# A change to a kernel

A Trainium2 kernel in raw Bass. Each change is traced through the code before it is run; then its result is given, and at the end why.

## The inputs

From the reference program:

~~~python
D_MODEL = 2048
BATCH = 1
SEQ = 512
DEPTH = 2
DEC_BATCH = 8
DEC_SEQ = 8
PAST_LEN = 1024
PAGE_SIZE = 128
N_A_LAYERS = DEPTH // 2
N_B_LAYERS = DEPTH - N_A_LAYERS
D_CONV = D_MODEL
CONV_WIDTH = 3
N_HEADS = 16
Q_LORA_RANK = 512
KV_LORA_RANK = 512
QK_NOPE_DIM = 128
QK_ROPE_DIM = 64
V_HEAD_DIM = 128
D_ATTN = N_HEADS * V_HEAD_DIM
SOFTMAX_SCALE = (QK_NOPE_DIM + QK_ROPE_DIM) ** -0.5
ROPE_THETA = 10000.0
RMS_EPS = 1e-6
Q_BLOCK = 128
kernel_name = "yoco_shortconv_mla_step"
_drawn_inputs = setup_inputs
def setup_inputs(seed: int = 0) -> dict:
    key = jax.random.key(seed)
    ks = jax.random.split(key, 26)
    f32 = jnp.float32
    n_pages = PAST_LEN // PAGE_SIZE
    n_used = DEC_BATCH * n_pages
    n_pool = n_used + max(1, n_used // 4)
    nrm = lambda k, shape, s: jax.random.normal(k, shape, f32) * s
    page_table = jax.random.permutation(ks[0], n_pool)[:n_used].reshape(DEC_BATCH, n_pages).astype(jnp.int32)
    return {
        'x_prompt': nrm(ks[1], (BATCH, SEQ, D_MODEL), 1.0),
        'x_sample': nrm(ks[2], (DEC_BATCH, DEC_SEQ, D_MODEL), 1.0),
        'state_conv': nrm(ks[3], (N_A_LAYERS, DEC_BATCH, CONV_WIDTH - 1, D_CONV), 1.0),
        'cache_ckv': nrm(ks[4], (n_pool, PAGE_SIZE, KV_LORA_RANK), 1.0),
        'cache_kpe': nrm(ks[5], (n_pool, PAGE_SIZE, QK_ROPE_DIM), 1.0),
        'page_table': page_table,
        'c_prompt': nrm(ks[6], (BATCH, D_MODEL), 1.0),
        'c_sample': nrm(ks[7], (DEC_BATCH, D_MODEL), 1.0),
        'w_ada': nrm(ks[8], (DEPTH, D_MODEL, 3 * D_MODEL), 0.5 * D_MODEL ** -0.5),
        'b_ada': nrm(ks[9], (DEPTH, 3 * D_MODEL), 0.02),
        'g_pre': 1.0 + nrm(ks[10], (DEPTH, D_MODEL), 0.02),
        'g_post': 1.0 + nrm(ks[11], (DEPTH, D_MODEL), 0.02),
        'conv_w_in': nrm(ks[12], (N_A_LAYERS, D_MODEL, 4 * D_CONV), D_MODEL ** -0.5),
        'conv_w': nrm(ks[13], (N_A_LAYERS, CONV_WIDTH, D_CONV), CONV_WIDTH ** -0.5),
        'conv_w_out': nrm(ks[14], (N_A_LAYERS, D_CONV, D_MODEL), D_CONV ** -0.5),
        'kv_g_in': 1.0 + nrm(ks[15], (D_MODEL,), 0.02),
        'kv_w_down': nrm(ks[16], (D_MODEL, KV_LORA_RANK + QK_ROPE_DIM), D_MODEL ** -0.5),
        'kv_g_latent': 1.0 + nrm(ks[17], (KV_LORA_RANK,), 0.02),
        'kv_w_up': nrm(ks[18], (KV_LORA_RANK, N_HEADS, QK_NOPE_DIM + V_HEAD_DIM), KV_LORA_RANK ** -0.5),
        'mla_w_in': nrm(ks[19], (N_B_LAYERS, D_MODEL, Q_LORA_RANK + D_ATTN), D_MODEL ** -0.5),
        'mla_g_q': 1.0 + nrm(ks[20], (N_B_LAYERS, Q_LORA_RANK), 0.02),
        'mla_w_uq': nrm(ks[21], (N_B_LAYERS, Q_LORA_RANK, N_HEADS * (QK_NOPE_DIM + QK_ROPE_DIM)), Q_LORA_RANK ** -0.5),
        'mla_w_out': nrm(ks[22], (N_B_LAYERS, D_ATTN, D_MODEL), D_ATTN ** -0.5),
    }
def setup_inputs(seed=0):
    import zlib
    import numpy as np
    out = dict(_drawn_inputs(seed))
    spreads = {}
    factors = {'g_post': 7.071, 'kv_g_in': 2.749, 'kv_g_latent': 2.977, 'mla_g_q': 8.0}
    for name, (base, spread) in spreads.items():
        noise = np.random.default_rng([zlib.crc32(name.encode()), seed]).standard_normal(out[name].shape)
        drawn = base * np.exp(spread * noise) if base else spread * noise
        out[name] = __import__('jax').numpy.asarray(drawn.astype(out[name].dtype))
    for name, factor in factors.items():
        out[name] = (out[name] * factor).astype(out[name].dtype)
    return out
~~~

## The kernel

This version passes the check below. Parts that the changes do not touch are left out, as marked.

~~~python
from contextlib import ExitStack
import numpy as np
import concourse.bass as bass
from concourse import mybir
F32 = mybir.dt.float32
F32R = mybir.dt.float32r
I32 = mybir.dt.int32
ALU = mybir.AluOpType
ACT = mybir.ActivationFunctionType
AX = mybir.AxisListType
P = 128
D = 2048
KT = D // P
TP = 512
NB, NS = 8, 8
TS = NB * NS
T = TP + TS
HALF = T // 2
H = 16
# ... lines 20 to 29 left out
NEG = -1e30
G = 4
QT = TP // P
# ... lines 33 to 42 stand in the diff
AT4 = 4
RG = 32
ADA0 = 2 * KT // AT4
HG = 4
W_THREE = KT // 2
W_PRE = KT // 2
# ... lines 49 to 51 left out
W_KV = W_PAIR + PROD * (PAIRS - 1)
S_KV = W_PRE + 4 * (UNITS + PAIRS)
RAW_TURNS = W_PRE // 2 + UNITS + 2 + PAIRS - 1
PART_TURNS = 16 * (W_PRE // 2)
# ... lines 56 to 61 left out
W_GRP = W_MLA + 2 * (CT + H) + H // G
W_OUT = W_GRP + 6 * (H // G)
# ... lines 64 to 80 left out
class Chunk:
    def __init__(self, c, k=0, i=None):
        self.c, self.k, self.i = c, k, i
    def __add__(self, d):
        return Chunk(self.c + d, self.k, self.i)
    def at(self, d=0):
        return self.c + d if self.i is None else self.i * self.k + (self.c + d)
    @property
    def slot(self):
        return self.c % 2
    def turns(self):
        first = self.c // 2 + 1 if self.c < W_PRE else (self.c - W_KV) // 2 + (RAW_TURNS + 1)
        return first if self.i is None else self.i * (self.k // 2) + first
    def src(self):
        return self.at() if self.c < W_PRE else self.at(S_KV - W_KV)
def build(nc, wstream, adastream, x_in, small_in, cos_in, sin_in, pages, ptab, wk_in, wv_in,
          y_out, cst_out, ckv_out, kpe_out, rope_park, y_park):
    with ExitStack() as ctx:
# ... lines 99 to 130 left out
        BH, BL = (at(f"b12_{n}", xo + i * HK * HALF, [P, HK, HALF], F32R) for i, n in enumerate(("hi", "lo")))
        WR = at("w_raw", place(2 * CH), [P, 2, CH])
        WH = at("w_hi", place(2 * CH), [P, 2, CH], F32R)
        WL = at("w_lo", place(2 * CH), [P, 2, CH], F32R)
        po = place(2 * KT * T)
        OH = at("operand_hi", po, [P, KT * T], F32R)
        OL = at("operand_lo", po + KT * T, [P, KT * T], F32R)
# ... lines 138 to 143 left out
        QLAT = at("q_lat", po + 14336, [P, CT, NB, P])
# ... lines 145 to 180 left out
        UP = at("u_prompt", uo, [P, TP + 2])
# ... lines 182 to 195 left out
        RA11, RA12 = WR[:, 0, :], WR[:, 1, :]
        ZS = [at(f"silu_z{a}", ro + a * HALF, [P, HALF]) for a in range(2)]
        def piece(name, k, low):
            return at(name, po + low * KT * T + k * T + HALF, [P, HALF])
        P1, P5, C12, C22 = ([piece(f"{n}_{u}", k, u == "v") for u in "vu"]
                            for k, n in enumerate(("p1", "p5", "c12", "c22")))
        C21 = [piece(f"c21_{u}", 4 + i, 1) for i, u in enumerate("vu")]
        Y = [piece(f"y{a}", 6 + a, 1) for a in range(2)]
        C11 = [piece(f"c11_{u}", 4 + i, 0) for i, u in enumerate("vu")]
        ADA_THIRD = at("ada_third", po + 4 * T, [P, 4, T])[:, :, HALF:HALF + 2 * P]
        ADA6 = [ADA_RING[:, j, :] for j in range(2)] + [ADA_FIRST[:, j, :] for j in range(4)] + [RA22, RS1]
        ring_slot = [c % 8 if c < FIRST8 else (c - FIRST8) % RING for c in range(8 * ADA0)]
        ring_turn = [ring_slot[:c + 1].count(ring_slot[c]) for c in range(8 * ADA0)]
# ... lines 209 to 216 left out
        PS = ctx.enter_context(nc.psum_tensor("ps", [P, 8, 512], F32))
# ... lines 218 to 227 left out
        def wait(eng, s, value):
            if not isinstance(value, int) or value > 0:
                eng.wait_ge(s, value)
        def summed(n, which):
            return n * 4 + (1, 3, 2, 4)[which - 1]
# ... lines 233 to 241 stand in the diff
        def pair_unit(y, q):
            n = UNITS - 1 + q + y * (PAIRS - 1)
            return n, (q + 1) % 2, n - 2 if q > 1 else UNITS - 1 + y * (PAIRS - 1)
        def pair_raw(y, q, slot):
            return 16 * (RAW_BEFORE[y][slot] + q)
# ... lines 247 to 254 left out
        raw_landed = [sem(f"raw_landed{i}") for i in range(2)]
        w_hi_ready, w_lo_ready, w_used = sem("w_hi_ready"), sem("w_lo_ready"), sem("w_used")
# ... lines 257 to 261 left out
        part_sums, part_copied, part_evac = sem("part_sums"), sem("part_copied"), sem("part_evac")
        t_raw, t_hi, t_lo, pre_copied = (sem(n) for n in ("t_raw", "t_hi", "t_lo", "pre_copied"))
# ... lines 264 to 271 left out
        u_done, z_ready, gate_done = sem("u_done"), sem("z_ready"), sem("gate_done")
# ... lines 273 to 309 left out
        def load_pages(eng, b, dst, lo, hi, landed, used, per=0):
# ... lines 311 to 317 left out
        def _(sp):
            def load_w(n, width=CH):
                if n.i is not None or n.c >= 2:
                    sp.wait_ge(w_lo_ready, n.at(-1))
                src = wstream[bass.ds(n.src(), 1), :, 0:width].rearrange("a p n -> p (a n)")
                sp.dma_start(WR[:, n.slot, 0:width], src).then_inc(raw_landed[n.slot], 16)
            def load_ada(blk, j, dst, landed):
                src = adastream[bass.ds(blk, 1), bass.ds(j, 1), :, :].rearrange("a b p n -> p (a b n)")
                sp.dma_start(dst, src).then_inc(landed, 16)
            sp.dma_start(SM[:, :], small_in).then_inc(small_landed, 16)
            for q in range(4):
                w = KT * T // 4
                sp.dma_start(X[:, q * w:(q + 1) * w], x_in[:, q * w:(q + 1) * w]).then_inc(x_landed[q], 16)
# ... lines 331 to 338 stand in the diff
                    slot = ring_slot[c]
                    if ring_turn[c] > 1:
# ... lines 341 to 347 stand in the diff
                    sp.wait_ge(ada_used, FIRST8)
                    load_part(0, 3, RS1[:, :], a21_landed)
                    load_part(0, 3, RA22[:, :], a22_landed)
            for part, dst, landed in ((0, RA11, raw_landed[0]), (1, RA12, raw_landed[1])):
                sp.wait_ge(w_lo_ready, W_PRE - 1 + part)
                load_part(0, part, dst, landed)
            def load_mod(m, j):
                sp.wait_ge(ada_used, m * 8 + (8 * ADA0 - 2 + (j if j > 2 else (1, 2, 0)[j])))
                blk = m * 2 + (2 * ADA0 + j // 4)
                src = adastream[bass.ds(blk, 1), bass.ds(j % 4, 1), :, :].rearrange("a b p n -> p (a b n)")
                dst = ADA6[j % 3][:, :]
                if j % 3 == 2:
                    if isinstance(m, int) and m == 0:
                        sp.wait_ge(w_used, W_PRE)
                    src, dst = src.rearrange("p (k n) -> p k n", k=4), ADA_THIRD
                sp.dma_start(dst, src).then_inc(ada_landed[j % 3], 16)
            def park_y(m):
# ... lines 365 to 393 stand in the diff
            for q, idx in enumerate((1, 2, 4)):
                for j in ((3, 4, 5), (), (6, 7))[q]:
                    load_mod(m, j)
                if q == 0:
                    sp.wait_ge(y_parked, 32 * m)
                if q == 2:
                    sp.wait_ge(part_sums, summed(UNITS - 1, 4))
                    load_part(UNITS, 0, WR[:, 0, :], raw_landed[0])
                sp.wait_ge(w_used, operand(m, 0, idx).at(1))
                sp.dma_start(B1[:, 4 * q * T:4 * (q + 1) * T], y_park[:, 4 * q * T:4 * (q + 1) * T]).then_inc(x_landed[q], 16)
            sp.wait_ge(w_lo_ready, operand(m, 0, 5).at(1))
# ... lines 405 to 407 left out
            sp.wait_ge(w_lo_ready, operand(m, 0, 6).at(1))
# ... lines 409 to 411 left out
            for i, (unit, part) in enumerate(((UNITS, 1), (UNITS, 3), (UNITS + 1, 0), (UNITS + 1, 1))):
                sp.wait_ge(w_lo_ready, W_PLAIN + i + 1)
# ... lines 414 to 417 left out
            sp.wait_ge(gate_done, KT)
            sp.dma_start(cst_out, CST[:, :]).then_inc(stored, 16)
            def load_pair(y, q, part, dst, landed):
                sp.dma_start(dst, wstream[S_PAIRS[y] + 4 * q + part, :, :]).then_inc(landed, 16)
# ... lines 422 to 431 left out
            def b1_back(first, end):
                c = slice(first * T, end * T)
                sp.dma_start(B1[:, c], y_park[:, c]).then_inc(x_landed[first // 4], 16)
            def pair_loads(y, q):
                n = pair_unit(y, q)[0]
                if q < PAIRS - 1:
# ... lines 438 to 441 left out
                    sp.wait_ge(w_lo_ready, pair_operand(y, q, 4).at(1))
                    load_pair(y, q + 1, 2, RA21[:, :], a21_landed)
                    sp.wait_ge(w_lo_ready, pair_operand(y, q, 5).at(1))
                    load_pair(y, q + 1, 1, RA12, raw_landed[1])
                    park_pair(y, q - 1)
                    sp.wait_ge(w_lo_ready, pair_operand(y, q, 6).at(1))
# ... lines 448 to 450 left out
            for g, idx in enumerate((1, 2)):
                sp.wait_ge(w_used, pair_operand(0, PAIRS - 1, idx).at(1))
# ... lines 453 to 513 left out
            def group_loads(g, n, last):
                for k in range(6):
                    load_w(n + k)
                if last:
                    sp.wait_ge(tables_landed, 48)
                    sp.wait_ge(w_used, W_OUT)
# ... lines 520 to 545 left out
            load_pair(1, 1, 2, RA21[:, :], a21_landed)
            load_pair(1, 1, 3, RS1[:, :], a21_landed)
# ... lines 548 to 557 stand in the diff
            sp.dma_start(YA[:, :], y_park[:, 8 * T:11 * T]).then_inc(x_landed[2], 16)
            sp.dma_start(YM[:, :], y_park[:, 11 * T:12 * T]).then_inc(x_landed[2], 16)
            for g, idx in enumerate((1, 2)):
                sp.wait_ge(w_used, pair_operand(1, PAIRS - 1, idx).at(1))
# ... lines 562 to 573 left out
        def _(pool):
            def rest(n, width=CH):
                pool.wait_ge(w_hi_ready, n.at(1))
# ... lines 577 to 584 stand in the diff
                rest(Chunk(W_KV + 2, 2, i))
                rest(Chunk(W_KV + 3, 2, i))
            rest(Chunk(W_OUT + 1))
# ... lines 588 to 605 left out
        def _(pe):
            def tile(n, p, ready=None, each=None, hi=OH, lo=OL, kts=KT, cols=P, split=2):
                per = kts // split
                last = None
                for q in range(split):
# ... lines 611 to 623 left out
                    pe.wait_ge(w_lo_ready, c.at(1))
# ... lines 625 to 631 left out
            def three_tiles(n, i, ready, each=None):
                for w in (WH, WL):
                    pe.wait_ge(w_hi_ready if w is WH else w_lo_ready, n.at(1))
# ... lines 635 to 648 left out
            def ada_chunk(j, slot, turns, bank, third=False):
                pe.wait_ge(ada_landed[slot], turns * 16)
                for kk in range(2):
                    k = 2 * j + kk
                    for g in range(4):
                        c = 512 * kk + P * g
                        w = ADA_THIRD[:, c // 256, c % 256:c % 256 + P] if third else ADA6[slot][:, c:c + P]
# ... lines 656 to 676 stand in the diff
                for k in range(HK):
                    for x in (hi, lo):
                        pe.matmul(PS[:, bank, 0:HALF], WH[:, c.slot, k * P:(k + 1) * P], x(k),
                                  start=(first and k == 0 and x is hi), stop=False, skip_group_check=True)
                pe.wait_ge(w_lo_ready, c.at(1))
                for k in range(HK):
                    done = pe.matmul(PS[:, bank, 0:HALF], WL[:, c.slot, k * P:(k + 1) * P], hi(k),
                                     start=False, stop=(last and k == HK - 1), skip_group_check=True)
                done.then_inc(w_used, 1)
            def block(kh, a):
                return [lambda k, x=x: x[:, (k + HK * kh) * T + a * HALF:(k + HK * kh) * T + (a + 1) * HALF] for x in (OH, OL)]
            def mixed(kind, kh, a):
                return [lambda k: TH[:, kind, k, :], lambda k: TL[:, k + HK * kh, a, :]]
# ... lines 690 to 696 stand in the diff
                        if j == 0:
# ... lines 698 to 717 stand in the diff
                modulation(2)
                pe.wait_ge(part_copied, copied_to(n, "p1"))
                product(operand(m, u, 3), *B21, a, False, True)
                modulation(3)
                pe.wait_ge(part_evac, evacuated(n, "u2"))
                pe.wait_ge(t_hi, 4)
                pe.wait_ge(t_lo, 5)
                product(operand(m, u, 4), *T_3, b, False, False)
                modulation(4)
                pe.wait_ge(part_copied, copied_to(n, "p5"))
                product(operand(m, u, 5), *B22, c, False, True)
                modulation(5)
                pe.wait_ge(part_evac, evacuated(n, "u3"))
                pe.wait_ge(t_hi, 5)
                pe.wait_ge(t_lo, 6)
                product(operand(m, u, 6), *T_4, b, False, True)
                modulation(6)
# ... lines 735 to 760 left out
            pe.sem_inc(pv_done, BEGUN)
# ... lines 762 to 765 left out
            pe.wait_ge(var_ready, 1)
            for i in range(ADA0):
# ... lines 768 to 782 stand in the diff
            def plain_part(c, banks, blocks, first, split, ready):
                pe.wait_ge(w_hi_ready, c.at(1))
                for (hi, lo), bank, halves_ready in zip(blocks, banks, ready):
# ... lines 786 to 791 left out
                pe.wait_ge(w_lo_ready, c.at(1))
# ... lines 793 to 797 left out
            pe.wait_ge(u_done, KT)
            pe.wait_ge(part_evac, evacuated(UNITS - 2, "c21"))
# ... lines 800 to 812 left out
            def pair_products(y, q):
                n, u, before = pair_unit(y, q)
                a, b, c = (0, 1, 2) if u else (3, 4, 5)
                if q == 1:
                    if y == 0:
                        pe.wait_ge(z_ready, KT)
# ... lines 819 to 824 left out
                pe.wait_ge(part_evac, evacuated(before, "c12"))
# ... lines 826 to 828 left out
                pe.wait_ge(part_evac, evacuated(before, "c21"))
# ... lines 830 to 834 left out
                pe.wait_ge(part_evac, evacuated(n, "u2"))
# ... lines 836 to 840 left out
                pe.wait_ge(part_evac, evacuated(n, "u3"))
# ... lines 842 to 1108 left out
        def _(act):
            def round_w(n, width=CH):
                if n.i is not None or n.c >= 2:
                    act.wait_ge(w_used, n.at(-1))
                act.wait_ge(raw_landed[n.slot], n.turns() * 16)
                act.activation(WH[:, n.slot, 0:width], WR[:, n.slot, 0:width], ACT.Copy).then_inc(w_hi_ready, 1)
# ... lines 1115 to 1121 left out
            for s in (*co["evac"], *wo["evac"], *qa_evac, *z1_evac):
                act.sem_inc(s, BEGUN)
            act.wait_ge(small_landed, 16)
            act.activation(small("c"), small("c"), ACT.Silu).then_inc(silu_c, 1)
# ... lines 1126 to 1132 left out
            def split_high(kh, a, h, done):
                lo = h * (HK // 2)
                dst = part_block(OH, kh, a, lo, HK // 2) if (kh, a) != (0, 1) else BH[:, lo:lo + HK // 2, :]
                act.activation(dst, part_block(B1, kh, a, lo, HK // 2), ACT.Copy).then_inc(done, 1)
            def y_high(kh, a, h):
                group = 2 * kh + h
                act.wait_ge(x_landed[group], 32)
                if group == 3:
                    act.wait_ge(gate_done, KT)
                act.wait_ge(w_used, operand(KT - 1, 0, ((0, 4), (3, 5))[kh][a]).at(1))
                split_high(kh, a, h, y_hi)
            def round_plain(i):
                c = Chunk(W_PLAIN + i)
                act.wait_ge(w_used, c.at(-1))
                act.wait_ge(raw_landed[i % 2], PART_TURNS + 16 * (UNITS + 1 + i // 2))
                act.activation(WH[:, c.slot, :], WR[:, i % 2, :], ACT.Copy).then_inc(w_hi_ready, 1)
            def blocks(kh, a, lo=0, n=HK):
                return X[:, :].rearrange("p (k a n) -> p k a n", a=2, n=HALF)[:, HK * kh + lo:HK * kh + lo + n, a, :]
            def mixed_hi(kind, kh, a, raw, lo=0, n=HK):
                act.wait_ge(t_raw, raw)
                act.activation(TH[:, kind, lo:lo + n, :], blocks(kh, a, lo, n), ACT.Copy).then_inc(t_hi, 1)
            def round_part(c, raw, ready, count):
                act.wait_ge(ready, count)
# ... lines 1156 to 1162 stand in the diff
                if i == 5:
# ... lines 1164 to 1183 stand in the diff
                act.activation(P1[v][:, :], PS[:, a, 0:HALF], ACT.Copy).then_inc(part_copied, 1)
                if first:
                    act.wait_ge(ada_used, 8 * ADA0)
                    mixed_hi(2, 0, 1, 5)
                round_part(operand(m, u, 3), RA12, raw_landed[1], n * 16 + (PART_TURNS + 16))
                act.wait_ge(w_used, operand(m, u, 1).at(1))
                wait(act, part_evac, evacuated(n - 2, "c22"))
# ... lines 1191 to 1196 stand in the diff
                    y_high(0, 0, 0)
                round_part(operand(m, u, 6), RA22[:, :], a22_landed, n * 16 + (A21_TURNS + 16))
                if last:
                    y_high(0, 0, 1)
                if not last:
# ... lines 1202 to 1213 stand in the diff
            unit(KT - 1, 0, last=True)
            y_high(0, 1, 0)
# ... lines 1216 to 1225 left out
            def mixed_out(kind, kh, a, raw):
                act.wait_ge(t_raw, raw)
                act.activation(TH2[:, kind, :, :], part_block(B1, kh, a), ACT.Copy).then_inc(t_hi, 1)
# ... lines 1229 to 1238 left out
            def pair_square(y, q, j, a):
                n = pair_unit(y, q)[0]
                if q == 0:
                    act.wait_ge(w_used, (W_PLAIN, W_OUT)[y] + 3 + j)
                elif j == 0:
                    act.wait_ge(w_used, pair_operand(y, q, 3).at(1))
                    act.wait_ge(part_evac, evacuated(n, "c12"))
                else:
                    act.wait_ge(part_evac, evacuated(n, "c21" if a == 0 else "c22"))
                act.wait_ge((co, wo)[y]["sq_used"][j], q + BEGUN)
                return act.activation(SQ[j][:, a * HALF:(a + 1) * HALF], pair_sources(y, q)[j][a], ACT.Square)
            def pair_scale(y, q, j):
                v = pair_unit(y, q)[1]
                src, dst = pair_sources(y, q)[j], ((C11, C12), (C21, C22))[j]
                n = TP - HALF
                if q == 0:
                    act.wait_ge(gain_ready, y + 1)
                    act.wait_ge(u_done, KT)
# ... lines 1257 to 1364 left out
            def gate_tiles(i, n, between=None):
                for j in range(2):
# ... lines 1367 to 1370 left out
                    dst = B1[:, i * (2 * T) + j * T:i * (2 * T) + (j + 1) * T]
# ... lines 1372 to 1485 left out
        def _(dve):
            steps = [0, None]
            def step(ins):
# ... lines 1489 to 1492 left out
                else:
                    i, per, first = steps[1]
                    dve.wait_ge(dve_step, (i - first) * per + steps[0] if first else i * per + steps[0])
# ... lines 1496 to 1505 left out
            def rstd(k, n, reg):
                r = RS[(reg - 1) % 2]
                dve.wait_ge(stat_done, k)
                dve.tensor_scalar(halves(r[:, :]), PS[:, 6:8, 0:HALF], 1.0 / n, EPS, ALU.mult, ALU.add).then_inc(var_ready, 1)
# ... lines 1510 to 1515 left out
            def mod_turn(n, bank):
                dve.wait_ge(ada_used, n * 8)
                dve.transpose(TURN[:, :, :].rearrange("p a n -> p (a n)"), PS[:, bank, 0:P]).then_inc(ada_turned, 1)
# ... lines 1519 to 1533 left out
            def rest(k, hi_done, n, ready):
                dve.wait_ge(hi_done, n)
                c = slice(k * T, (k + 1) * T)
                dve.tensor_tensor(OL[:, c], B1[:, c], OH[:, c].bitcast(F32), ALU.subtract).then_inc(ready, 1)
# ... lines 1538 to 1543 stand in the diff
            def mix(out, x, y, lo, n):
                dve.tensor_tensor(blocks(X, *out, lo, n), blocks(X, *x, lo, n), blocks(X, *y, lo, n), ALU.subtract).then_inc(t_raw, 1)
                raws[0] += 1
# ... lines 1547 to 1562 left out
            def part_lo(c, raw):
                dve.wait_ge(w_hi_ready, c.at(1))
                dve.tensor_tensor(WL[:, c.slot, :], raw, WH[:, c.slot, :].bitcast(F32), ALU.subtract).then_inc(w_lo_ready, 1)
# ... lines 1566 to 1568 left out
            for q in range(4):
                dve.wait_ge(x_landed[q], 16)
# ... lines 1571 to 1577 stand in the diff
                dve.wait_ge(mod_done, i + 1)
                scale_table(KT + 2 * i, ("gpre", 2 * i), 1.0, 2 * i, 2)
                for k in (2 * i, 2 * i + 1):
                    h = X[:, k * T:(k + 1) * T]
                    step(dve.tensor_tensor(h, h, R0[:, :], ALU.mult))
                    modulate(h, k, 0, h_raw)
                for k in (2 * i, 2 * i + 1):
                    c = slice(k * T, (k + 1) * T)
                    dve.wait_ge(h_hi, k + 1)
                    dve.tensor_tensor(OL[:, c], X[:, c], OH[:, c].bitcast(F32), ALU.subtract).then_inc(h_ready, 1)
# ... lines 1588 to 1593 left out
                if i == 6:
                    mixed_lo(1, 1, 1, 2, 4, 0)
# ... lines 1596 to 1609 stand in the diff
            def conv_state(m):
                copy(CST[:, bass.ds(m * 18, 2)], UP[:, TP:TP + 2])
                copy(CST[:, bass.ds(m * 18 + 2, 16)].rearrange("p (b t) -> p b t", b=NB), US[:, :, NS:NS + 2])
            def conv_tap(m, k):
                cs = toks(ACC[:, TP:T])
                w = SM[:, bass.ds(m * 3 + (_C["cw"][0] + k), 1)]
                if k == 0:
                    dve.tensor_scalar(ACC[:, 0:TP], UP[:, 0:TP], w, None, ALU.mult)
                    step(dve.tensor_scalar(cs, US[:, :, 0:NS], w, None, ALU.mult))
                else:
                    dve.scalar_tensor_tensor(out=ACC[:, 0:TP], in0=UP[:, k:k + TP], scalar=w, in1=ACC[:, 0:TP],
                                             op0=ALU.mult, op1=ALU.add)
                    step(dve.scalar_tensor_tensor(out=cs, in0=US[:, :, k:k + NS], scalar=w, in1=cs,
                                                  op0=ALU.mult, op1=ALU.add))
            def gate(m, a):
                g, o, y = (C21, C22)[a][0], ACC[:, a * HALF:(a + 1) * HALF], Y[a][:, :]
                if a == 0:
                    dve.wait_ge(z_ready, m + 1)
                    if not isinstance(m, int) or m < KT - 1:
                        wait(dve, y_parked, m * 32)
                if isinstance(m, int) and m == KT - 1:
                    dve.wait_ge(w_used, operand(m, 0, 6).at(1))
                    y = B1[:, m * T + a * HALF:m * T + (a + 1) * HALF]
                step(dve.tensor_tensor(o, o, g[:, :], ALU.mult))
                last = dve.tensor_tensor(y, o, ZS[a][:, :], ALU.mult)
                if a:
                    last.then_inc(gate_done, 1)
            def modulation(m):
                dve.wait_ge(mod_done, m + ADA0)
                mod_turn(m + (ADA0 + 1), 6)
                o = _C["bada"][0]
                mod_bias(m + (ADA0 + 1), MOD[:, bass.ds(m * AT4 + 2 * KT, AT4), :],
                         SM[:, bass.ds(m * AT4 + (2 * KT + o), AT4)].unsqueeze(2).broadcast_to([P, AT4, NM]))
# ... lines 1643 to 1649 left out
            def split_low(kh, a, h, rounded, done):
                dve.wait_ge(*rounded)
                lo = h * (HK // 2)
                hi, dst = ((part_block(t, kh, a, lo, HK // 2) for t in (OH, OL)) if (kh, a) != (0, 1)
                           else (t[:, lo:lo + HK // 2, :] for t in (BH, BL)))
                dve.tensor_tensor(dst, part_block(B1, kh, a, lo, HK // 2), hi.bitcast(F32), ALU.subtract).then_inc(done, 1)
# ... lines 1656 to 1658 left out
                dve.wait_ge(t_raw, raws[0])
            def mix_first(y):
# ... lines 1661 to 1667 stand in the diff
                    mixed_lo(1, 1, 1, 3, 7, HK // 2)
                part_sum(RA21[:, :], RA11, RA21[:, :], ALU.subtract, (raw_landed[0], n * 16 + (PART_TURNS + 16)), (part_sums, summed(n, 1)))
                part_sum(RA11, RS1[:, :], RA11, ALU.subtract, (part_sums, summed(n, 3)), (w_lo_ready, operand(m, u, 1).at(1)))
                part_lo(operand(m, u, 2), RA11)
                consume(1)
                part_lo(operand(m, u, 3), RA12)
                part_sum(RA12, RA12, RA11, ALU.subtract, (part_sums, summed(n, 2)), (w_lo_ready, operand(m, u, 3).at(1)))
                if first:
                    mixed_lo(2, 0, 1, 4, 7, 0, HK)
                consume(2)
# ... lines 1678 to 1684 stand in the diff
                    mixed_lo(3, 1, 0, 5, 7, 0, HK)
                consume(3)
                part_lo(operand(m, u, 5), RA12)
# ... lines 1688 to 1691 left out
                dve.tensor_tensor(C22[v][:, :], PS[:, b, 0:HALF], P1[v][:, :], ALU.add).then_inc(part_evac, 1)
# ... lines 1693 to 1697 left out
                dve.wait_ge(part_evac, evacuated(n, "u3"))
                dve.wait_ge(part_copied, copied_to(n, "p5"))
                dve.tensor_tensor(C22[v][:, :], C22[v][:, :], P5[v][:, :], ALU.add).then_inc(part_evac, 1)
                dve.wait_ge(w_used, operand(m, u, 5).at(1))
                dve.tensor_tensor(C12[v][:, :], PS[:, c, 0:HALF], C12[v][:, :], ALU.add).then_inc(part_evac, 1)
# ... lines 1703 to 1709 left out
                dve.tensor_tensor(C21[v][:, :], PS[:, b, 0:HALF], P1[v][:, :], ALU.add).then_inc(part_evac, 1)
                dve.wait_ge(part_evac, evacuated(n, "c21"))
            def from_first(m):
                def consume(slot):
                    if slot == 1:
                        conv_inputs(m)
                    elif slot == 2:
                        conv_state(m)
                        conv_tap(m, 0)
                    elif slot == 3:
                        conv_tap(m, 1)
                    else:
                        conv_tap(m, 2)
                return consume
            def from_second(m):
                def consume(slot):
# ... lines 1726 to 1738 stand in the diff
            gate(KT - 1, 1)
            dve.wait_ge(gate_done, KT)
            part_lo(Chunk(W_PLAIN + 1), WR[:, 1, :])
# ... lines 1742 to 1749 left out
            dve.sem_inc(gain_ready, 1)
# ... lines 1751 to 1777 left out
            def pair_samples(y, q, j):
                dve.wait_ge((co, wo)[y]["evac"][j], q + 1 + BEGUN)
                b = toks((C12, C22)[j][pair_unit(y, q)[1]][:, TP - HALF:HALF])
                dve.tensor_tensor(b, b, AT[:, 2 * q + j, 1:NM].unsqueeze(2).broadcast_to([P, NB, NS]), ALU.mult).then_inc((co, wo)[y]["scaled"][j], 1)
            def pair_sums(y, q):
# ... lines 1783 to 1796 left out
                if q == 1:
                    if y == 0:
                        dve.wait_ge(z_ready, KT)
                else:
                    dve.wait_ge(y_parked, pairs_parked(y, q - 1))
                dve.tensor_tensor(C12[v][:, :], PS[:, b, 0:HALF], P1[v][:, :], ALU.add).then_inc(part_evac, 1)
# ... lines 1803 to 1957 left out
            def group(g):
# ... lines 1959 to 1978 left out
                def sample_query(j):
                    dve.wait_ge(qlat_done, g * G + (j + 1))
                    dst = QLAT[:, :, :, bass.ds(g * (G * NS) + j * NS, NS)]
# ... lines 1982 to 2102 left out
            dve.sem_inc(gain_ready, 1)
# ... lines 2104 to 2129 left out
def kernel(x_prompt, x_sample, state_conv, cache_ckv, cache_kpe, page_table, c_prompt, c_sample,
# ... lines 2131 to 2142 left out
    def chunks(w, kts, cols):
        k, n = w.shape
        a = w.reshape(k // (kts * P), kts, P, n // cols, cols).transpose(3, 0, 2, 1, 4)
        return a.reshape(-1, P, kts * cols)
    def padded(w, tiles):
        a = chunks(w, 2, tiles * P)
        return np.concatenate([a, np.zeros(a.shape[:2] + (CH - a.shape[2],), a.dtype)], axis=2)
    x = np.concatenate([x_prompt[0].T, x_sample.reshape(TS, D).T], axis=1)
    w_in = conv_w_in[0].reshape(D, 4, KT, P)[:, [1, 2, 3, 0]].transpose(0, 2, 1, 3).reshape(D, -1)
# ... lines 2152 to 2160 left out
    mla, turned = chunks(mla_w_in[0], 8, P), chunks(rope, CT, 256)
    before = W_MIX - W_MLA
    mixed = [mla[:before]]
    for g in range(H // G):
        mixed += [mla[before + 4 * g:before + 4 * g + 4], turned[g:g + 1]]
# ... lines 2166 to 2172 stand in the diff
    assert wstream.shape[0] == S_PAIRS[1] + 4 * PAIRS
    ada = np.concatenate([w_ada[0], w_ada[1]], axis=1)
# ... lines 2175 to 2187 left out
        np.eye(P, dtype=np.float32), np.ones((P, P), np.float32), mask, mask8], axis=1)
# ... lines 2189 to 2221 left out
~~~

## The check

Each version is built for the chip and then run in the instruction-level simulator with its race detector on. The run must end, and the outputs must be finite and agree with the reference within bounds. A version can fail by a data race, a semaphore race, a deadlock, NaN or inf, wrong values, a read of memory that it has not written, or a refusal by the build. The simulator fills memory that was never written with NaN and refuses most reads of bytes that still belong to an earlier tile.

## Change 1, to the kernel above

~~~diff
--- before.py
+++ after.py
@@ -33,10 +33,9 @@
 SO_BEGUN = G
 CH = 1024
 CH3 = 2 * 3 * P
-CH2 = 2 * 2 * P
 HK = KT // 2
 PROD = 7
-UNITS = 2 * KT - 1
+UNITS = 2 * KT - 2
 RING = 6
 FIRST8 = 40
 NM = NB + 1
@@ -233,9 +232,11 @@
         def copied_to(n, which):
             return n * 2 + {"p1": 1, "p5": 2}[which]
         def evacuated(n, which):
-            return n * 5 + {"u2": 1, "u3": 2, "c22": 3, "c12": 4, "c21": 5}[which]
+            return (n + 1) * 5 + {"u2": 1, "u3": 2, "c22": 3, "c12": 4, "c21": 5}[which]
+        def unit_number(m, u):
+            return 2 * m + u - 1
         def operand(m, u, idx):
-            c = W_PRE + PROD * u + idx
+            c = W_PRE + PROD * (u - 1) + idx
             return Chunk(c + 2 * PROD * m) if isinstance(m, int) else Chunk(c, 2 * PROD, m)
         def pair_operand(y, q, idx):
             return Chunk((W_PAIR, W_PAIR2)[y] + PROD * (q - 1) + idx)
@@ -331,8 +332,8 @@
             sp.dma_start(PTB[:, :], ptab).then_inc(tables_landed, 16)
             def load_part(unit, part, dst, landed):
                 sp.dma_start(dst, wstream[bass.ds(unit * 4 + (W_PRE + part), 1), :, :].rearrange("a p n -> p (a n)")).then_inc(landed, 16)
-            load_w(Chunk(0), CH2)
-            load_w(Chunk(1), CH2)
+            load_w(Chunk(0))
+            load_w(Chunk(1))
             for i in range(ADA0):
                 for j in range(8):
                     c = 8 * i + j
@@ -341,7 +342,7 @@
                         sp.wait_ge(ada_used, max(d for d in range(c) if ring_slot[d] == slot) + 1)
                     load_ada(2 * i + j // 4, j % 4, ADA6[slot][:, :], ada_landed[slot])
                 if 1 <= i < W_PRE - 1:
-                    load_w(Chunk(i + 1), CH2)
+                    load_w(Chunk(i + 1))
                 if i == 5:
                     sp.wait_ge(var_ready, 1)
                     load_part(0, 2, RA21[:, :], a21_landed)
@@ -365,29 +366,34 @@
                 sp.wait_ge(gate_done, m + 1)
                 for a in range(2):
                     sp.dma_start(y_park[:, bass.ds(m * T + a * HALF, HALF)], Y[a][:, :]).then_inc(y_parked, 16)
-            def unit_loads(m, u):
-                unit = 2 * m + u
+            def unit_loads(m, u, first=False):
+                unit = unit_number(m, u)
                 for j in (() if u else (3, 4, 5)):
                     load_mod(m, j)
                 sp.wait_ge(part_sums, summed(unit, 2))
                 load_part(unit + 1, 3, RS1[:, :], a21_landed)
                 sp.wait_ge(part_sums, summed(unit, 4))
                 load_part(unit + 1, 0, RA11, raw_landed[0])
+                for j in (3, 4, 5) if first else ():
+                    load_mod(m, j)
                 sp.wait_ge(w_lo_ready, operand(m, u, 4).at(1))
                 load_part(unit + 1, 2, RA21[:, :], a21_landed)
                 sp.wait_ge(w_lo_ready, operand(m, u, 5).at(1))
                 load_part(unit + 1, 1, RA12, raw_landed[1])
-                for j in (0, 1, 2) if u else (6, 7):
-                    load_mod(m + u, j)
+                for j in (0, 1, 2) if u and not first else (6, 7):
+                    load_mod(m if first else m + u, j)
                 sp.wait_ge(w_lo_ready, operand(m, u, 6).at(1))
                 load_part(unit + 1, 3, RA22[:, :], a22_landed)
+                for j in (0, 1, 2) if first else ():
+                    load_mod(m + 1, j)
             for j in range(3):
                 load_mod(0, j)
             def conv_loads(m):
                 unit_loads(m, 0)
                 unit_loads(m, 1)
                 park_y(m)
-            conv_loads(0)
+            unit_loads(0, 1, True)
+            park_y(0)
             with sp.Fori(1, KT - 1) as m:
                 conv_loads(m)
             m = KT - 1
@@ -548,10 +554,9 @@
             load_pair(1, 1, 3, RA22[:, :], a22_landed)
             load_w(Chunk(W_OUT + 2))
             load_w(Chunk(W_OUT + 3))
-            sp.wait_ge(w_lo_ready, W_OUT + 3)
-            load_pair(1, 1, 1, RA12, raw_landed[1])
-            sp.wait_ge(w_lo_ready, W_OUT + 4)
-            load_pair(1, 1, 0, RA11, raw_landed[0])
+            for n in (W_OUT + 2, W_OUT + 3):
+                sp.wait_ge(w_lo_ready, n + 1)
+                load_pair(1, 1, n % 2, WR[:, n % 2, :], raw_landed[n % 2])
             for q in range(1, PAIRS):
                 pair_loads(1, q)
             sp.wait_ge(y_parked, pairs_parked(1, PAIRS - 2))
@@ -577,8 +582,8 @@
                 pool.tensor_tensor(WL[:, n.slot, 0:width], WR[:, n.slot, 0:width], WH[:, n.slot, 0:width].bitcast(F32),
                                    ALU.subtract).then_inc(w_lo_ready, 1)
             with pool.Fori(0, W_PRE // 2) as i:
-                rest(Chunk(0, 2, i), CH2)
-                rest(Chunk(1, 2, i), CH2)
+                rest(Chunk(0, 2, i))
+                rest(Chunk(1, 2, i))
             pool.wait_ge(w_lo_ready, W_KV + 2)
             assert (W_PAIR2 - W_KV) % 2
             with pool.Fori(0, (W_PAIR2 - W_KV) // 2 - 2) as i:
@@ -656,21 +661,25 @@
                         last = pe.matmul(PS[32 * g:32 * g + 32, bank, 0:P], small("c", 32 * k, 32), w,
                                          start=(k == 0), stop=(k == KT - 1), skip_group_check=True)
                 last.then_inc(ada_used, 1)
-            def two_tiles(n, i):
+            def four_tiles(n, i):
+                def parts(t):
+                    if t < 2:
+                        return [(PS[:, bank, 0:HALF], slice(a * HALF, (a + 1) * HALF)) for a, bank in enumerate(((5, 1), (2, 7))[t])]
+                    return [(PS[:, t + 1, 0:TP], slice(0, TP)), (PS[:, (5, 7)[t - 2], HALF:HALF + TS], slice(TP, T))]
                 for w in (WH, WL):
                     pe.wait_ge(w_hi_ready if w is WH else w_lo_ready, n.at(1))
                     for kk in range(2):
                         k = 2 * i + kk
                         if w is WH:
                             pe.wait_ge(h_ready, k + 1)
-                        for t in range(2):
-                            for a in range(2):
-                                bank = 2 * t + a if t + a < 2 else 7
+                        for t in range(4):
+                            for out, tokens in parts(t):
+                                clears = t < 2 or tokens.start == 0
                                 for x in (OH, OL) if w is WH else (OH,):
-                                    last = pe.matmul(PS[:, bank, 0:HALF], w[:, n.slot, (2 * kk + t) * P:(2 * kk + t + 1) * P],
-                                                     x[:, k * T + a * HALF:k * T + (a + 1) * HALF],
-                                                     start=(w is WH and k == 0 and x is OH),
-                                                     stop=(w is WL and k == KT - 1))
+                                    last = pe.matmul(out, w[:, n.slot, (4 * kk + t) * P:(4 * kk + t + 1) * P],
+                                                     x[:, k * T + tokens.start:k * T + tokens.stop],
+                                                     start=(clears and w is WH and k == 0 and x is OH),
+                                                     stop=(w is WL and k == KT - 1), skip_group_check=True)
                 last.then_inc(w_used, 1)
             def product(c, hi, lo, bank, first, last):
                 pe.wait_ge(w_hi_ready, c.at(1))
@@ -690,7 +699,8 @@
             B11, B21, B22 = block(0, 0), block(1, 0), block(1, 1)
             T_1, T_2, T_3, T_4 = mixed(0, 0, 0), mixed(1, 1, 1), mixed(2, 0, 1), mixed(3, 1, 0)
             def unit(m, u, mods):
-                n = 2 * m + u
+                n = unit_number(m, u)
+                first = isinstance(m, int) and m == 0
                 a, b, c = (0, 1, 2) if u else (3, 4, 5)
                 def modulation(slot):
                     for j in mods[slot]:
@@ -698,20 +708,23 @@
                             pe.wait_ge(ada_turned, m + ADA0)
                         slot = j % 3
                         ada_chunk(j, slot, m * (2 if slot == 2 else 3) + (j // 3 + 1 + ring_slot.count(slot)), 6, slot == 2)
-                if u:
+                if not u:
+                    pe.wait_ge(z_ready, m)
+                    pe.wait_ge(u_done, m)
+                elif not first:
                     pe.wait_ge(u_done, m + 1)
-                else:
-                    wait(pe, z_ready, m)
                 product(operand(m, u, 0), *B11, a, True, False)
                 modulation(0)
                 wait(pe, part_evac, evacuated(n - 2, "c12"))
-                if u and isinstance(m, int) and m == 0:
+                if first:
                     pe.wait_ge(pre_copied, 1)
                 pe.wait_ge(t_hi, 1)
                 pe.wait_ge(t_lo, 3)
                 product(operand(m, u, 1), *T_1, c, True, False)
                 modulation(1)
                 wait(pe, part_evac, evacuated(n - 2, "c21"))
+                if first:
+                    pe.wait_ge(pre_copied, 2)
                 pe.wait_ge(t_hi, 3)
                 pe.wait_ge(t_lo, 4)
                 product(operand(m, u, 2), *T_2, b, True, False)
@@ -768,15 +781,15 @@
                 if i >= 2:
                     pe.wait_ge(ada_turned, i - 1)
                 for j in range(8):
-                    ada_chunk(j, ring_slot[8 * i + j], ring_turn[8 * i + j], 5 + i % 2)
+                    ada_chunk(j, ring_slot[8 * i + j], ring_turn[8 * i + j], (0, 6)[i % 2])
                 if i:
-                    two_tiles(Chunk(i - 1), i - 1)
-            two_tiles(Chunk(W_PRE - 1), W_PRE - 1)
+                    four_tiles(Chunk(i - 1), i - 1)
+            four_tiles(Chunk(W_PRE - 1), W_PRE - 1)
             pe.wait_ge(ada_turned, ADA0)
             def conv_units(m):
                 unit(m, 0, [(), (0, 1, 2), (), (), (), (3, 4, 5), ()])
                 unit(m, 1, [(), (), (), (6, 7), (), (), ()])
-            conv_units(0)
+            unit(0, 1, [(), (0, 1, 2), (), (3, 4, 5), (), (6, 7), ()])
             with pe.Fori(1, KT - 1) as m:
                 conv_units(m)
             unit(KT - 1, 0, [(0, 1, 2), (), (), (3, 4, 5), (), (), (6, 7)])
@@ -1156,7 +1169,7 @@
                 act.wait_ge(w_used, c.at(-1))
                 act.activation(WH[:, c.slot, :], raw, ACT.Copy).then_inc(w_hi_ready, 1)
             for i in range(W_PRE):
-                round_w(Chunk(i), CH2)
+                round_w(Chunk(i))
                 for k in (2 * i, 2 * i + 1):
                     act.wait_ge(h_raw, k + 1)
                     act.activation(OH[:, k * T:(k + 1) * T], X[:, k * T:(k + 1) * T], ACT.Copy).then_inc(h_hi, 1)
@@ -1164,20 +1177,18 @@
                     mixed_hi(0, 0, 0, 1)
                 if i == 6:
                     mixed_hi(1, 1, 1, 3, 0, HK // 2)
-            round_part(operand(0, 0, 0), RA11, raw_landed[0], PART_TURNS + 16)
+            round_part(operand(0, 1, 0), RA11, raw_landed[0], PART_TURNS + 16)
             mixed_hi(1, 1, 1, 6, HK // 2, HK // 2)
             def unit(m, u, first=False, last=False):
-                n = 2 * m + u
+                n = unit_number(m, u)
                 v = 0 if u == 0 else 1
                 a, b, c = (0, 1, 2) if u else (3, 4, 5)
                 round_part(operand(m, u, 1), RS1[:, :], part_sums, summed(n, 1))
-                if u:
+                if u and not first:
                     silu(m)
                 if first:
-                    act.wait_ge(w_used, W_PRE)
-                    for dst, bank in ((C12[1], 1), (C21[1], 2), (C22[1], 7)):
-                        done = act.activation(dst[:, :], PS[:, bank, 0:HALF], ACT.Copy)
-                    done.then_inc(pre_copied, 1)
+                    for dst, bank in ((C12[1], 1), (C22[1], 7)):
+                        act.activation(dst[:, :], PS[:, bank, 0:HALF], ACT.Copy).then_inc(pre_copied, 1)
                 round_part(operand(m, u, 2), RA11, part_sums, summed(n, 2))
                 act.wait_ge(w_used, operand(m, u, 0).at(1))
                 wait(act, part_evac, evacuated(n - 2, "c21"))
@@ -1191,6 +1202,7 @@
                 act.activation(P5[v][:, :], PS[:, c, 0:HALF], ACT.Copy).then_inc(part_copied, 1)
                 if first:
                     mixed_hi(3, 1, 0, 7)
+                    first_gate()
                 round_part(operand(m, u, 4), RA21[:, :], part_sums, summed(n, 3))
                 round_part(operand(m, u, 5), RA12, part_sums, summed(n, 4))
                 if last:
@@ -1202,12 +1214,21 @@
                     round_part(operand(m, u, 7), RA11, raw_landed[0], n * 16 + (PART_TURNS + 32))
             def silu(m):
                 act.wait_ge(w_used, operand(m, 0, 3).at(1))
-                wait(act, gate_done, m)
+                act.wait_ge(gate_done, m)
                 act.activation(ZS[0][:, :], PS[:, 3, 0:HALF], ACT.Silu)
-                act.wait_ge(part_evac, evacuated(2 * m, "c12"))
+                act.wait_ge(part_evac, evacuated(unit_number(m, 0), "c12"))
                 act.activation(ZS[1][:, :], C12[0][:, :], ACT.Silu).then_inc(z_ready, 1)
-            unit(0, 0, first=True)
-            unit(0, 1)
+            def first_gate():
+                n = TP - HALF
+                act.activation(C21[0][:, :], PS[:, 4, 0:HALF], ACT.Copy)
+                act.activation(C22[0][:, 0:n], PS[:, 4, HALF:TP], ACT.Copy)
+                act.activation(C22[0][:, n:HALF], PS[:, 7, HALF:HALF + TS], ACT.Copy).then_inc(pre_copied, 1)
+                act.activation(ZS[0][:, :], PS[:, 3, 0:HALF], ACT.Silu)
+                act.activation(ZS[1][:, 0:n], PS[:, 3, HALF:TP], ACT.Silu)
+                act.activation(ZS[1][:, n:HALF], PS[:, 5, HALF:HALF + TS], ACT.Silu).then_inc(z_ready, 1)
+            act.wait_ge(w_used, W_PRE)
+            act.activation(C21[1][:, :], PS[:, 2, 0:HALF], ACT.Copy).then_inc(pre_copied, 1)
+            unit(0, 1, first=True)
             with act.Fori(1, KT - 1) as m:
                 unit(m, 0)
                 unit(m, 1)
@@ -1538,6 +1559,7 @@
             for s in (*co["sq_used"], *wo["sq_used"], *qa_sq_used, kv_sq_used, qlat_evac, o_done, olt_evac):
                 dve.sem_inc(s, BEGUN)
             dve.sem_inc(so_evac, SO_BEGUN)
+            dve.sem_inc(part_evac, evacuated(0, "u2") - 1)
             def blocks(t, kh, a, lo, n):
                 return t[:, :].rearrange("p (k a n) -> p k a n", a=2, n=HALF)[:, HK * kh + lo:HK * kh + lo + n, a, :]
             raws = [0]
@@ -1571,7 +1593,7 @@
             for i in range(ADA0):
                 if i:
                     dve.wait_ge(mod_done, i)
-                mod_turn(i + 1, 5 + i % 2)
+                mod_turn(i + 1, (0, 6)[i % 2])
                 bias = small("bada", 0, 2 * KT).rearrange("p (a k) -> p a k", a=2)[:, :, 2 * i:2 * i + 2]
                 mod_bias(i + 1, MOD[:, 0:2 * KT, :].rearrange("p (a k) n -> p a k n", a=2)[:, :, 2 * i:2 * i + 2, :],
                          bias.unsqueeze(3).broadcast_to([P, 2, 2, NM]))
@@ -1596,14 +1618,15 @@
                     part_sum(RS1[:, :], RA21[:, :], RS1[:, :], ALU.add, (a21_landed, A21_TURNS + 32))
             mix_rest(HK // 2, False)
             dve.wait_ge(w_lo_ready, W_PRE)
-            part_lo(operand(0, 0, 0), RA11)
+            part_lo(operand(0, 1, 0), RA11)
             mixed_lo(0, 0, 0, 1, 6, HK // 2)
             mix((1, 0), (1, 0), (1, 1), HK // 2, HK // 2)
             step(dve.memset(UP[:, 0:2], 0.0))
             def conv_inputs(m):
                 so = _C["state"][0]
                 copy(US[:, :, 0:2], SM[:, bass.ds(m * (2 * NB) + so, 2 * NB)].rearrange("p (b t) -> p b t", b=NB))
-                dve.tensor_tensor(UP[:, 2:2 + HALF], PS[:, 0, 0:HALF], C21[1][:, :], ALU.mult)
+                bank = 5 if isinstance(m, int) and m == 0 else 0
+                dve.tensor_tensor(UP[:, 2:2 + HALF], PS[:, bank, 0:HALF], C21[1][:, :], ALU.mult)
                 dve.tensor_tensor(UP[:, 2 + HALF:2 + TP], C12[1][:, 0:TP - HALF], C22[1][:, 0:TP - HALF], ALU.mult)
                 dve.tensor_tensor(US[:, :, 2:2 + NS], toks(C12[1][:, TP - HALF:HALF]), toks(C22[1][:, TP - HALF:HALF]), ALU.mult).then_inc(u_done, 1)
                 dve.wait_ge(u_done, m + 1)
@@ -1661,7 +1684,7 @@
                 dve.wait_ge((y_ready, o_ready)[y], 4)
                 mix_out((0, 0), (0, 1), (0, 0))
             def unit(m, u, consume, last=False, first=False):
-                n, v = 2 * m + u, u
+                n, v = unit_number(m, u), u
                 b, c = (1, 2) if u else (4, 5)
                 part_lo(operand(m, u, 1), RS1[:, :])
                 if first:
@@ -1678,7 +1701,7 @@
                 dve.wait_ge(w_used, operand(m, u, 2).at(1))
                 dve.wait_ge(part_copied, copied_to(n, "p1"))
                 if not u:
-                    wait(dve, z_ready, m)
+                    dve.wait_ge(z_ready, m)
                 dve.tensor_tensor(C12[v][:, :], PS[:, b, 0:HALF], P1[v][:, :], ALU.add).then_inc(part_evac, 1)
                 part_lo(operand(m, u, 4), RA21[:, :])
                 if first:
@@ -1726,13 +1749,26 @@
                     if slot in (1, 3):
                         gate(m, slot // 2)
                 return consume
-            def conv(m, first=False):
-                if first:
-                    dve.wait_ge(pre_copied, 1)
-                unit(m, 0, from_first(m), first=first)
+            def conv(m):
+                unit(m, 0, from_first(m))
                 unit(m, 1, from_second(m))
                 modulation(m)
-            conv(0, True)
+            def from_tiles(slot):
+                if slot == 1:
+                    dve.wait_ge(pre_copied, 3)
+                    conv_inputs(0)
+                elif slot == 2:
+                    conv_state(0)
+                    conv_tap(0, 0)
+                elif slot == 3:
+                    conv_tap(0, 1)
+                    conv_tap(0, 2)
+                else:
+                    dve.wait_ge(pre_copied, 4)
+                    gate(0, 0)
+                    gate(0, 1)
+            unit(0, 1, from_tiles, first=True)
+            modulation(0)
             loop(1, KT - 1, 5, conv)
             unit(KT - 1, 0, from_first(KT - 1), last=True)
             gate(KT - 1, 0)
@@ -2166,7 +2202,7 @@
     mixed.append(mla[before + H:])
     out = chunks(mla_w_out[0], 8, P)
     wstream = np.concatenate([
-        padded(w_in[:, :2 * P], 2), chunks(w_in[:, 2 * P:], 8, P), chunks(conv_w_out[0], 8, P),
+        chunks(w_in[:, :4 * P], 2, 4 * P), chunks(w_in[:, 4 * P:], 8, P), chunks(conv_w_out[0], 8, P),
         padded(kv_w_down[:, :3 * P], 3), chunks(kv_w_down[:, 3 * P:R], 8, P),
         chunks(kv_w_down[:, R:], KT, ROPE), *mixed, groups,
         out[[0, 2, 1, 3]], out[4:]])
~~~

### Trace

1. Hunks in order.
- Constants: `CH2` goes; `UNITS` is 30 instead of 31.
- Numbering: `evacuated` gains one unit of 5; `unit_number(m, u) = 2m+u-1`; `operand` starts 7 earlier.
- SP: full-width `load_w`; `unit_loads(0, 1, True)` replaces `conv_loads(0)`; the second-layer tail picks its slot by `n % 2`.
- Pool: full width.
- PE: `four_tiles` writes banks 1, 2, 3, 4, 5, 7; ada uses banks (0, 6); new waits in `unit`; new `mods` for m=0.
- ACT: full width, `pre_copied` in four steps, `first_gate`.
- DVE: `part_evac` preset, `mod_turn` banks, `conv_inputs(0)` from bank 5, `from_tiles`.
- Host: `wstream` starts with four tiles per chunk.

2. Stream layout. `chunks(w_in[:, :4*P], 2, 4*P)` gives 8 chunks of 2·512=1024=`CH`, which is `W_PRE`. The remaining 60 tiles in two K halves give 120 chunks, equal to 4·30. Unit 0 holds tiles 4 and 5, the first two of m=1, which is what `unit(0, 1)` makes. `(4*kk+t)*P` ends at 1024, inside a slot. The layout agrees.

3. PSUM regions in `four_tiles`. HALF=288, TP=512, TS=64. Tile 0 is bank 5 and bank 1 at 0:288; tile 1 is bank 2 and bank 7; tile 2 is bank 3 at 0:512 plus bank 5 at 288:352; tile 3 is bank 4 plus bank 7 at 288:352. Does the tail in bank 5 accumulate on stale data, or erase tile 0? `clears` is false for the tails, and tile 0's start=True in bank 5 comes earlier in the same k=0 pass. The Trainium skill's PSUM page says that a start clears the bits of the whole bank, and that a later matmul without it overwrites where a bit is clear. Tile 1 does the same for bank 7. Each column's first write overwrites and later ones add.

4. Ada banks. i=0 uses bank 0, i=1 bank 6, and from i=2 PE waits for `ada_turned, i - 1`. `mod_turn` uses the same pair. The statistics in banks 6:8 are read before `var_ready, 1`, on which PE waits. Bank 0 is next written by `operand(0, 1, 0)` after `pe.wait_ge(ada_turned, ADA0)`. Closed.

5. Bank reuse in `unit(0, 1)`: a, b, c = 0, 1, 2. Product 1 writes bank 2 after `pre_copied` 1, which is the `C21[1]` copy of bank 2. Product 2 writes bank 1 after `pre_copied` 2, which is the `C12[1]` copy of bank 1. The third increment is `C22[1]` from bank 7. `conv_inputs(0)` waits for 3, then multiplies bank 5 by `C21[1]` and `C12[1]` by `C22[1]`: tile 0 times tile 1 in both halves. Correct.

6. The gate. `gate` takes g from `C21[0]`, `C22[0]` and silu from `ZS`. `first_gate` fills `C21[0]` from bank 4 at 0:288, `C22[0][0:224]` from 288:512 and 224:288 from bank 7's tail; `ZS` comes from bank 3 and bank 5's tail. DVE waits for `pre_copied` 4 and `z_ready` 1. The C pieces lie in the second token half of OL, and ACT waited for `w_used, W_PRE` before its first piece write, so PE has finished reading there. The address `ro` behind `ZS` is set in lines left out.

7. Does PE overwrite banks 3, 4, 5 too early? At m=1, u=0 PE waits for `z_ready` 1 and `u_done` 1 before product 0. `z_ready` is on the last `first_gate` instruction; `u_done` covers DVE's bank 5 read. Closed.

8. Can DVE (`conv_inputs`, bank 5) and ACT (silu tail, bank 5) read together? The PSUM page counts two readers on one bank as a collision. ACT reaches `first_gate` after `w_used` of operand 1, which does not depend on `u_done`, so no printed semaphore orders the pair. The distance: DVE's `part_lo(operand 2)` starts when ACT's rounding of operand 2 ends, and the bank 5 read follows after about 1100 cycles of subtraction and a small copy, then takes roughly 0.5 µs. From the same moment ACT still has the P1 copy, a 2304-element `mixed_hi`, a 1024-element rounding, the P5 copy, another 2304-element `mixed_hi` and five smaller reads, about 7 µs. They do not overlap in time, and the bytes are disjoint and only read. This is a remaining risk.

9. Counters. `evacuated(0, "u2") - 1` = 5, so the preset is 5 and unit 0 moves it from 5 to 10. At m=1, u=0, n-2=-1 gives values up to 5, already met; at n=2, `evacuated(0, "c21")`=10 is a real wait. `copied_to` and `summed` start at 0 with unit 0. `operand(0,1,0)`=8 and `operand(1,0,0)`=15, contiguous; the last, `operand(15,0,6)`, is 217. `unit(15,0)` has n=29=`UNITS-1`. `u_done`, `z_ready`, `gate_done` still reach 16. DVE steps for m=0 are three taps and two gates, 5, as `loop(1, KT-1, 5, conv)` has per trip.

10. Parity. The chunk count falls by 7, so slots flip after the convolution. `round_plain` takes raw from `i % 2` and WH from `c.slot`; `load_w` takes slot and `raw_landed` from `c % 2`, with `(c - W_KV)//2` equal for both of a pair, and both raw counters have had the same number of turns. The hard-wired tail at `W_OUT + 2` is replaced by `n % 2`. `W_PAIR2 - W_KV` is unchanged. Left-out lines may name slots directly.

11. Deadlock on the m=0 ada loads. Mods 0, 1, 2 wait for `ada_used` 63, 64, 62 and `w_used` 8, all met before the unit. Mods 3, 4, 5 need 65 to 67, met by `modulation(1)`; SP reaches them after `summed(0,4)`, which needs w_lo of operand 3 and so `w_used` of operand 1 only. `modulation(3)` follows. Mods 6, 7 need 68, 69 after w_lo of operand 5, which needs product 3 and not `modulation(5)`. Mods of m=1 need 70 to 72: 70 is given by `modulation(3)`, 71 and 72 by `modulation(5)`. SP then waits for `gate_done` 1 from slot 4, whose inputs ACT gives without SP. No cycle.

12. Weighing. Layout, bank reuse, counters and load order close on printed lines. The riskiest new access is the read of bank 5 by two engines: its write-after-read side is closed by `pe.wait_ge(z_ready, m)` and `pe.wait_ge(u_done, m)`, and the two reads are far apart in time. Hidden slot uses and the address of `ZS` are the remainder. The forecast is a pass.

Verdict before the run: it passes the check (chance of passing: 77 in 100).

### Result

The version failed with a data race.

~~~text
PsumBankConflict: PSUM bank conflict (core 0): DVE READ(ps) and the earlier Activation READ(ps) both use PSUM bank 5, partitions 0-31, and nothing orders them: the earlier instruction is Activation instruction #62 and engine DVE is only synchronized with Activation instructions through #51.
Prior Instruction I-11706 : ACT Activation out=[dt.float32@silu_z1_139_set+224:[[288, 128], [1, 64]]] in=[dt.float32@ps_set+2848:[[4096, 128], [1, 64]], 0, 1, 0] func=ActivationFunctionType.Silu  update:S[z_ready]++1
Current Instruction I-13667 : DVE TensorTensor out=[dt.float32@u_prompt_118_set+2:[[514, 128], [1, 288]]] in=[dt.float32@ps_set+2560:[[4096, 128], [1, 288]], dt.float32@c21_u_149_set:[[288, 128], [1, 288]]] op=AluOpType.mult 
~~~

## Trying a fix

Step 8 found this fault: `conv_inputs` (I-13667) and the silu tail (I-11706, Activation #62) both read bank 5, with DVE synchronized only through #51. The tail needs `u_done` 1 before it; making DVE wait for `z_ready` would instead hold the convolution behind the whole gate.

~~~diff
--- before.py
+++ after.py
@@ -1226,4 +1226,5 @@
                 act.activation(ZS[0][:, :], PS[:, 3, 0:HALF], ACT.Silu)
                 act.activation(ZS[1][:, 0:n], PS[:, 3, HALF:TP], ACT.Silu)
+                act.wait_ge(u_done, 1)
                 act.activation(ZS[1][:, n:HALF], PS[:, 5, HALF:HALF + TS], ACT.Silu).then_inc(z_ready, 1)
             act.wait_ge(w_used, W_PRE)
~~~

The increment of `u_done` follows DVE's bank 5 read, so the tail now comes after it. DVE reaches that increment with `pre_copied` 3 and the rounding of operand 2, both issued by ACT before `first_gate`, so no cycle arises. No other printed pair of DVE and ACT reads shares a bank in this unit without order. What remains is a fault hidden behind this one: the storage of `ZS`, or a slot named in left-out lines after the parity flip. Chance of passing: 80 in 100.

The patched version failed with a semaphore race.

~~~text
SemaphoreRace: DVE (I-15587) increments semaphore 103:w_lo_ready from 354 to 355 and is not ordered after SP (I-1647)'s wait for it >= 354, which can be met by Pool (I-2443) (incremented it to 354) and also by this update: on hardware the wait may pass after either.
~~~

### A second try, on top of the first

The bank 5 fault is gone; the semaphore race that it hid now shows. SP (I-1647) waits for `w_lo_ready` 354, which fits `n + 1` for `n = W_OUT + 3`; the base of `W_OUT` likely gives 350. Pool (I-2443) supplies 354; DVE (I-15587) takes it to 355 for `pair_operand(1, 1, 0)`. Before the change, part 0 was loaded into `RA11` behind the wait for `W_OUT + 4`, which ordered that increment. Chunk `W_OUT + 2` now has slot 0, so the `n % 2` loop loads part 0 after 353 only. ACT can round it and DVE subtract it while chunk `W_OUT + 3` awaits Pool. Both loads must follow 354. SP is the printed place, and part 1 needs that wait anyway to reuse slot 1.

~~~diff
--- before.py
+++ after.py
@@ -555,6 +555,6 @@
             load_w(Chunk(W_OUT + 2))
             load_w(Chunk(W_OUT + 3))
+            sp.wait_ge(w_lo_ready, W_OUT + 4)
             for n in (W_OUT + 2, W_OUT + 3):
-                sp.wait_ge(w_lo_ready, n + 1)
                 load_pair(1, 1, n % 2, WR[:, n % 2, :], raw_landed[n % 2])
             for q in range(1, PAIRS):
~~~

DVE's increment to 355 needs the raw load of part 0, which SP now issues only after its wait for 354, so it is ordered behind both that wait and Pool's increment. Pool's work on the last two plain chunks needs neither pair load, so no cycle arises. The remaining risk is the turn count of `raw_landed[1]` in left-out lines, since slot 1 now carries the odd chunk; slot 0's count was evidently met. Chance of passing: 82 in 100.

The patched version passed the check.

The run confirms that both faults are gone in the check; the patched version was not run on a chip. Both patches cure by ordering. The silu tail can no longer overlap DVE's bank 5 read in `conv_inputs(0)`, and part 0's load can no longer overlap Pool's work on chunk `W_OUT + 3`. "Both loads must follow 354" holds for part 1; for part 0, a wait on DVE before its increment would also do. `W_OUT` at 350 was a guess at left-out lines, and so was reading the increment to 355 as that of `pair_operand(1, 1, 0)`; the passing run fits both. "Slot 1 now carries the odd chunk" is no change, since `slot` is `self.c % 2` in both versions; what changed is that the chunk in slot 1 is now `W_OUT + 3`, the later of the two.

## Why change 1 failed

The bank rule is on the Trainium skill's PSUM page: two engines on one bank and quadrant must be ordered, reads against reads included, disjoint columns too. Before the change `conv_inputs(0)` read bank 0, and ACT's three early copies read banks 1, 2 and 7, so the two did not share one.

On a chip, overlapping reads raise `PSUM_COLLISION` and mostly return wrong data. Whether these two would overlap in time is not run; the code does not prevent it.

For the semaphore, an increment that a wait for at least a count does not count is safe when it is ordered after the wait, or after the increments the wait counted. DVE's was neither. Coming early, it could stand in for Pool's, and SP could load part 1 over the raw weights in slot 1 that Pool still has to read. The old order, part 0 behind the last wait, had prevented this.

The trace in hindsight. Step 8 found the pair and wrote that "no printed semaphore orders the pair", then set it aside as a remaining risk on estimated durations: "They do not overlap in time, and the bytes are disjoint and only read." Neither excuse counts: the PSUM page it cited counts reads of disjoint columns too, and estimated durations do not order two engines. Following `pre_copied` would have settled it: increment 3 is the `C22[1]` copy, and the `ZS[1]` read of bank 5 stands later on ACT.

Step 12 called the write-after-read side closed, which is a different hazard, and let the two reads pass as "far apart in time".

Step 10 missed the second fault. It checked which slot each load takes, and not which part then comes behind which wait: `n % 2` swapped the two parts. Its claim that both raw counters have had the same number of turns was asserted and not counted. The patched version keeps the loads into both slots and moves only the wait.

Step 6's "The C pieces lie in the second token half of OL" holds for `C21[0]` and `C22[0]`, which the gate uses, but `piece` puts `C12[1]` and `C22[1]` in OH; the wait for `w_used, W_PRE` covers both.

To carry over. When a change packs a second result into a PSUM bank, list every engine that reads or writes that bank and quadrant and find a semaphore ordering each cross-engine pair, two reads of disjoint columns included. An estimate of when the accesses run is not an order. When a parity flip swaps two loads, recheck which later increments each wait was ordering, besides the slots.
